# A change to a kernel

A Trainium2 kernel in raw Bass for eight cores. Each change is traced through the code before it is run; then its result is given, and at the end why.

## The inputs

From the reference program:

~~~python
D_MODEL = 1024
BATCH = 8
SEQ = 2048
DEPTH = 1
Q_BLOCK = 128
POOL_WIDTH = D_MODEL // 2
POOL_WINDOWS = (2, 4, 8, 16)
N_POOL_GROUPS = len(POOL_WINDOWS)
POOL_GROUP = POOL_WIDTH // N_POOL_GROUPS
SB_HEAD_DIM = 64
SB_HEADS = (D_MODEL // 2) // SB_HEAD_DIM
SB_WIDTH = SB_HEADS * SB_HEAD_DIM
IN_WIDTH = POOL_WIDTH + 3 * SB_WIDTH
N_BRANCHES = 2
D_FF = 4 * D_MODEL
RMS_EPS = 1e-6
def setup_inputs(seed: int = 0) -> dict:
    key = jax.random.key(seed)
    ks = jax.random.split(key, 20)
    f32 = jnp.float32
    nrm = lambda k, shape, fan_in: jax.random.normal(k, shape, f32) * (fan_in ** -0.5)
    gain = lambda k, n: 1.0 + 0.02 * jax.random.normal(k, (n,), f32)
    return {
        "x": jax.random.normal(ks[0], (BATCH, SEQ, D_MODEL), f32),
        "g_pre_mix": gain(ks[1], D_MODEL),
        "w_in": nrm(ks[2], (D_MODEL, IN_WIDTH), D_MODEL),
        "w_pool_mix": nrm(ks[3], (N_POOL_GROUPS, POOL_GROUP, POOL_GROUP), POOL_GROUP),
        "pool_scale": gain(ks[4], POOL_WIDTH),
        "w_br_pool": nrm(ks[5], (POOL_WIDTH, D_MODEL), POOL_WIDTH),
        "w_br_sb": nrm(ks[6], (SB_WIDTH, D_MODEL), SB_WIDTH),
        "w_gate": nrm(ks[7], (D_MODEL, N_BRANCHES * D_MODEL), D_MODEL),
        "b_gate": 0.01 * jax.random.normal(ks[8], (N_BRANCHES * D_MODEL,), f32),
        "w_out": nrm(ks[9], (D_MODEL, D_MODEL), D_MODEL),
        "g_post_mix": gain(ks[10], D_MODEL),
        "g_pre_mlp": gain(ks[11], D_MODEL),
        "w_up": nrm(ks[12], (D_MODEL, D_FF), D_MODEL),
        "w_down": nrm(ks[13], (D_FF, D_MODEL), D_FF),
        "g_post_mlp": gain(ks[14], D_MODEL),
    }
~~~

## The kernel

This version passes the check below.

~~~python
import numpy as np
import ml_dtypes
from collections import Counter
from contextlib import ExitStack
import concourse.bass as bass
import concourse.mybir as mybir
from concourse.bass_utils import run_bass_kernel_spmd
F32 = mybir.dt.float32
BF16 = mybir.dt.bfloat16
I32 = mybir.dt.int32
AF = mybir.ActivationFunctionType
ALU = mybir.AluOpType
S = 2048
D = 1024
NT = S // 128
NP = 4
EPS = 1e-6
MAGIC = 1597463007.0
WIN = (2, 4, 8, 16)
NB = 3
UNITS = []
def _add(kind, p, n, j=0):
    for i in range(n):
        UNITS.append((kind, p, i, j))
for _p in range(2):
    for _kind in ("T1", "Q", "K", "V"):
        _add(_kind, _p, 4)
for _p in range(2):
    _add("U", _p, 4)
for _p in range(NP):
    for _dc in range(9):
        if _dc < 8:
            UNITS.append(("GA", _p, _dc, 0))
            UNITS.append(("GB", _p, _dc, 0))
        if _p == 0 and _dc in (1, 2):
            _add("PM", _dc - 1, 4)
        if _dc:
            UNITS.append(("BP", _p, _dc - 1, 0))
            UNITS.append(("BS", _p, _dc - 1, 0))
    if _p + 2 < NP:
        _add("T1", _p + 2, 4)
    for _t in range(4):
        _add("O", _p, 2, _t)
    if _p + 2 < NP:
        for _kind in "UQKV":
            _add(_kind, _p + 2, 4)
    _add("T2", _p, 4)
    if _p + 2 < NP:
        _add("PM", _p + 2, 4)
    _add("UP", _p, 32)
    for _half in range(2):
        for _pair in range(2):
            for _j in range(4):
                UNITS.append(("DN", _p, 2 * _pair, 4 * _half + _j))
                UNITS.append(("DN", _p, 2 * _pair + 1, 4 * _half + _j))
AT_U = {u: n for n, u in enumerate(UNITS)}
COST = {"T1": 1.5, "T2": 1.5, "PM": 1, "BP": 4, "BS": 4}
BANK = {}
DONE = {}
ACTS = {}
VECS = {}
RELS = {}
FREED = []
_nd = _na = _nv = _nr = 0
for _u in UNITS:
    _kind, _p, _i, _j = _u
    _first, _last = (_j % 4 == 0, _j % 4 == 3) if _kind == "DN" else (True, True)
    if _first:
        BANK[_u] = len(FREED)
        FREED.append(None)
    else:
        BANK[_u] = BANK[(_kind, _p, _i, _j - 1)]
    if _last:
        _nd += 1
        if _kind in ("BP", "BS", "UP", "O") or (_kind == "DN" and _j == 7):
            _nv += 1
            FREED[BANK[_u]] = ("v", _nv)
        else:
            _na += 1
            FREED[BANK[_u]] = ("a", _na)
        if _kind == "UP":
            _nr += 1
    DONE[_u], ACTS[_u], VECS[_u], RELS[_u] = _nd, _na, _nv, _nr
CHUNKS = []
CHUNK_OF = {}
def _chunk(key, units):
    for u in units:
        CHUNK_OF[u] = len(CHUNKS)
    CHUNKS.append((key, units[-1]))
for _c, _kind in enumerate("QKVU"):
    _chunk(("win", (1, 2, 3, 0)[_c]), [(_kind, p, i, 0) for p in range(2) for i in range(4)])
for _p in range(NP):
    for _dc in range(8):
        _chunk(("g", _dc), [(k, _p, _dc, 0) for k in ("GA", "GB", "BP", "BS")])
    for _dh in range(2):
        _chunk(("o", _dh), [("O", _p, _dh, t) for t in range(4)])
    if _p + 2 < NP:
        for _c, _kind in enumerate("UQKV"):
            _chunk(("win", _c), [(_kind, _p + 2, i, 0) for i in range(4)])
    for _f in range(8):
        _chunk(("up", _f), [("UP", _p, 4 * _f + i, 0) for i in range(4)])
    for _half in range(2):
        for _j in range(4):
            _chunk(("dn", 4 * _half + _j), [("DN", _p, t, 4 * _half + _j) for t in range(4)])
USE = []
_uses = Counter()
for _key, _u in CHUNKS:
    _uses[_key] += 1
    USE.append(_uses[_key])
COPIES = list(_uses)
OPENS = {}
for _u in UNITS:
    if _u in CHUNK_OF:
        OPENS.setdefault(CHUNK_OF[_u], _u)
def store_use(key):
    return 1 if key[0] in ("win", "o") or key[1] % 2 == 0 else 2
def is_cast(m):
    return USE[m] <= store_use(CHUNKS[m][0])
def is_stored(m):
    return USE[m] == store_use(CHUNKS[m][0])
def casts(m):
    return sum(1 for i in range(m % 4, m + 1, 4) if is_cast(i))
STEPS = []
for _p in range(NP):
    for _hp in range(4):
        for _q in range(4):
            for _c in range(_p, -1, -1):
                STEPS.append(dict(p=_p, hp=_hp, q=_q, c=_c, diag=_c == _p, c0=128 * _q if _c == _p else 0,
                                  first=_q == 0 and _c == _p, last=_q == 3 and _c == 0, grp=4 * _p + _hp))
NST = len(STEPS)
NSLOT = NST + 4
END_OF = [max(n for n, t in enumerate(STEPS) if t["p"] == p) for p in range(NP)]
def _slots():
    out = [0] * len(UNITS)
    n = 0
    for lo, hi, first, last in ((("V", 0, 0, 0), ("GB", 0, 1, 0), 0, 21), (("GA", 0, 2, 0), ("DN", 2, 3, 6), 21, NSLOT)):
        a, b = AT_U[lo], AT_U[hi]
        w = [0.3 + (512 - STEPS[k]["c0"]) / 512 if k < NST else 0.5 for k in range(first, last)]
        total, share = sum(COST.get(UNITS[u][0], 8) for u in range(a, b + 1)), sum(w)
        done = got = 0.0
        for u in range(a, b + 1):
            done += COST.get(UNITS[u][0], 8)
            while n < last and (got + w[n - first]) / share <= done / total + 1e-9:
                got += w[n - first]
                n += 1
            out[u] = n
    for u in range(1, len(UNITS)):
        out[u] = max(out[u], out[u - 1])
    return out
SLOTS = _slots()
for _p in range(NP):
    assert SLOTS[AT_U[("BS", _p, 0, 0)] - 1] >= END_OF[_p] + 5, (_p, SLOTS[AT_U[("BS", _p, 0, 0)] - 1], END_OF[_p])
    if _p > 1:
        assert SLOTS[AT_U[("V", _p, 3, 0)]] <= END_OF[_p - 1] + 1
POOL_AT = {}
for _p in range(NP):
    for _k in range(12):
        _at = AT_U[("U", _p, 0, 0)] + (4 + _k // 2 + 2 * _p if _p < 2 else 4 + _k)
        POOL_AT.setdefault(_at, []).append((_p, _k // 3, _k % 3))
def build_nc():
    nc = bass.Bass("TRN2", target_bir_lowering=False)
    def dram_in(name, shape, dt=F32):
        return nc.dram_tensor(name, list(shape), dt, kind="ExternalInput").ap()
    x_d = dram_in("x", [S, D])
    w_d = {"win": dram_in("w_in", [4, 128, 4096]), "g": dram_in("w_gb", [8, 128, 3072]), "o": dram_in("w_out", [2, 128, 4096]),
           "up": dram_in("w_up", [8, 128, 4096]), "dn": dram_in("w_down", [8, 128, 4096])}
    wpm_d = dram_in("w_pool_mix", [4, 128, 128])
    gains_d = dram_in("gains", [4, 128, D])
    pscale_d = dram_in("pscale", [128, 4])
    bgate_d = dram_in("bgate", [128, 16])
    invcnt_d = dram_in("invcnt", [128, 64])
    ident_d = dram_in("ident", [128, 128], BF16)
    msk_d = dram_in("msk", [128, 512])
    out_d = nc.dram_tensor("out", [S, D], F32, kind="ExternalOutput").ap()
    wbf_d = nc.dram_tensor("wbf", [len(COPIES), 128, 4096], BF16).ap()
    es = ExitStack()
    with es:
        def sb(name, shape, dt):
            return es.enter_context(nc.sbuf_tensor(name, list(shape), dt))
        def sem(name):
            return es.enter_context(nc.semaphore(name))
        KT_ = sb("KT", [128, 8192], BF16)
        VV_ = sb("VV", [128, 8192], BF16)
        QT_ = sb("QT", [128, 4096], BF16)
        HT_ = sb("HT", [128, 8192], BF16)
        OT_ = sb("OT", [128, 4096], BF16)
        YP_ = sb("YP", [128, 4096], BF16)
        ATB = sb("ATB", [128, 16384], BF16)
        H2_ = sb("H2", [128, 4096], BF16)
        WS = sb("WS", [128, 16384], BF16)
        RR_ = sb("RR", [128, 2052], F32)
        AA_ = sb("AA", [128, 3072], BF16)
        AS_ = sb("AS", [128, 2048], BF16)
        MSK = sb("MSK", [128, 512], F32)
        GN = sb("GN", [128, 4096], F32)
        X1 = sb("X1", [128, 4096], F32)
        HB = sb("HB", [128, 2048], BF16)
        JK = sb("JK", [128, 1024], BF16)
        IDN = sb("IDN", [128, 128], BF16)
        WPM = sb("WPM", [128, 512], BF16)
        PSC = sb("PSC", [128, 4], F32)
        BGT = sb("BGT", [128, 16], F32)
        ICN = sb("ICN", [128, 64], F32)
        UH = sb("UH", [128, 64], F32)
        ST = sb("ST", [128, 192], F32)
        PZ = [es.enter_context(nc.psum_tensor("pz%d" % i, [128, 512], F32)) for i in range(3)]
        PT = es.enter_context(nc.psum_tensor("pt", [128, 1024], BF16))
        PO = es.enter_context(nc.psum_tensor("po", [128, 512], F32))
        PD = [es.enter_context(nc.psum_tensor("pd%d" % i, [128, 512], F32)) for i in range(NB)]
        KT = KT_[:].rearrange("p (c t) -> p c t", c=4)
        VV = VV_[:].rearrange("p (t e) -> p t e", t=16)
        QT = [QT_[:, i * 2048:(i + 1) * 2048].rearrange("p (c t) -> p c t", c=4) for i in range(2)]
        HT = [HT_[:, i * 4096:(i + 1) * 4096].rearrange("p (k t) -> p k t", k=8) for i in range(2)]
        OT = [OT_[:, i * 2048:(i + 1) * 2048].rearrange("p (c t) -> p c t", c=4) for i in range(2)]
        YP = [YP_[:, i * 2048:(i + 1) * 2048].rearrange("p (c t) -> p c t", c=4) for i in range(2)]
        H2 = H2_[:].rearrange("p (k t) -> p k t", k=8)
        AT = ATB[:].rearrange("p (c t) -> p c t", c=32)
        MT = ATB[:, 0:4096].rearrange("p (c t) -> p c t", c=8)
        ATf, H2f, HBf = ATB[:].bitcast(F32), H2_[:].bitcast(F32), HB[:].bitcast(F32)
        RR = [RR_[:, i * 1026:(i + 1) * 1026].rearrange("p (h n) -> p h n", h=2) for i in range(2)]
        AA = [AA_[:, i * 1024:(i + 1) * 1024].rearrange("p (h n) -> p h n", h=2) for i in range(3)]
        AS = [AS_[:, i * 1024:(i + 1) * 1024].rearrange("p (h n) -> p h n", h=2) for i in range(2)]
        PT3 = PT[:].rearrange("p (h n) -> p h n", h=2)
        HBS = [HB[:, 0:1024], HB[:, 1024:2048]]
        HALF = [HBf[:, 0:512], HBf[:, 512:1024]]
        SIG = [[ATf[:, 2048 + (2 * i + b) * 512:2560 + (2 * i + b) * 512] for b in range(2)] for i in range(2)]
        PRD = [[ATf[:, 4096 + (2 * i + b) * 512:4608 + (2 * i + b) * 512] for b in range(2)] for i in range(2)]
        OS = [ATf[:, 2048 + t * 1024:3072 + t * 1024] for t in range(4)]
        FFS = [H2f[:, t * 512:(t + 1) * 512] for t in range(4)]
        G1, G2, G3, G4 = [GN[:, i * 1024:(i + 1) * 1024] for i in range(4)]
        def x1(t):
            return X1[:, t * 1024:(t + 1) * 1024]
        def xs(i):
            if i < 8:
                return ATf[:, i * 1024:(i + 1) * 1024]
            return ATf[:, 6144 + (i % 4) * 1024:7168 + (i % 4) * 1024] if i % 4 < 2 else H2f[:, (i % 4 - 2) * 1024:(i % 4 - 1) * 1024]
        def plt_of(p):
            return ATB[:, 2048:4096] if p == 1 else ATB[:, 0:2048]
        def upool(p, i):
            if p == 1:
                return X1[:, i * 528:(i + 1) * 528]
            return ATf[:, 6144 + i * 528:6672 + i * 528] if i < 3 else H2f[:, (i - 3) * 528:(i - 2) * 528]
        def bank(u):
            return PD[BANK[u] % NB][:]
        def st(base, i, n=1):
            return ST[:, base + i:base + i + n]
        MS1, MSO, MSP, MSX, MSA, MSB, R1, RO, RX, RD, VA, VB, T16 = 0, 16, 32, 48, 64, 80, 96, 112, 128, 144, 160, 164, 168
        def slot(m):
            return WS[:, (m % 4) * 4096:(m % 4) * 4096 + 4096]
        def wblk(u, b, n=128):
            base = (CHUNK_OF[u] % 4) * 4096 + b * 128
            return WS[:, base:base + n]
        s_idn, s_msk, s_icn, s_psc, s_bgt, s_wpm = sem("idn"), sem("msk"), sem("icn"), sem("psc"), sem("bgt"), sem("wpm")
        s_gain = [sem("gain%d" % i) for i in range(4)]
        s_x = [sem("xin%d" % i) for i in range(NT)]
        s_r = [sem("resid%d" % i) for i in range(4)]
        s_w = [sem("wslot%d" % i) for i in range(4)]
        s_v = [sem("wback%d" % i) for i in range(4)]
        s_c = [sem("wcopy%d" % i) for i in range(len(COPIES))]
        s_out = sem("out")
        dmm, da, dv, rel, dnc = sem("dense_mm"), sem("dense_act"), sem("dense_vec"), sem("relu"), sem("down_chunk")
        sq, hb1, hb6, xa, mt_d, plt, vs = (sem("squares"), sem("h"), sem("h2"), sem("x1"), sem("merged"), sem("pooled"),
                                           sem("vec_chain"))
        dfa, dfb, fin = sem("down_a"), sem("down_b"), sem("final")
        qk_d, sg_d, rc_d, sc_d, su_d = sem("qk"), sem("sig"), sem("carry"), sem("scan"), sem("att")
        tr_d, ev_d, av_d, ot_d = sem("att_tr"), sem("att_ev"), sem("av"), sem("ot")
        order = [("x", i) for i in range(8)]
        for p in range(NP):
            order += [("x", 4 * p + 8 + t) for t in range(4) if p + 2 < NP]
            for t in range(4):
                order += [("o", 4 * p + t), ("p", 4 * p + t)]
            order += [("x1", 4 * p + t) for t in range(4)]
            order += [("da", 4 * p + t) for t in range(4)] + [("db", 4 * p + t) for t in range(4)]
        nsq = {k: i + 1 for i, k in enumerate(order)}
        def freed(e, u):
            if BANK[u] >= NB:
                kind, n = FREED[BANK[u] - NB]
                e.wait_ge(da if kind == "a" else dv, n)
        def released(e, m):
            kind, p, i, j = CHUNKS[m][1]
            if kind == "DN" and j % 4 < 3:
                e.wait_ge(dnc, 6 * p + 3 * (j // 4) + j % 4 + 1)
            else:
                e.wait_ge(dmm, DONE[CHUNKS[m][1]])
        def stored(e, m):
            if is_stored(m):
                e.wait_ge(s_c[COPIES.index(CHUNKS[m][0])], 16)
        def landed(e, m):
            n = casts(m)
            if is_cast(m):
                e.wait_ge(s_w[m % 4], 16 * n)
            else:
                e.wait_ge(s_v[m % 4], 16 * (m // 4 + 1 - n))
        def tensor(e):
            def attend(n):
                if n < NST:
                    t = STEPS[n]
                    p, hp, q, c, c0 = t["p"], t["hp"], t["q"], t["c"], t["c0"]
                    if n == 0 or STEPS[n - 1]["p"] != p:
                        e.wait_ge(da, ACTS[("K", p, 3, 0)])
                    if n:
                        e.wait_ge(sc_d, 2 * n - 1)
                    for hd in range(2):
                        rows = slice(64 * hd, 64 * hd + 64)
                        i = e.matmul(PZ[(2 * n + hd) % 3][:, c0:512], QT[p % 2][rows, hp, q * 128:q * 128 + 128],
                                     KT[rows, hp, c * 512 + c0:c * 512 + 512], start=True, stop=True)
                    i.then_inc(qk_d, 1)
                m = n - 2
                if 0 <= m < NST:
                    t = STEPS[m]
                    e.wait_ge(su_d, m + 1)
                    if m:
                        e.wait_ge(ev_d, m)
                    for hd in range(2):
                        for b in range(t["c0"] // 128, 4):
                            i = e.transpose(PT3[:, hd, b * 128:b * 128 + 128], AA[m % 3][:, hd, b * 128:b * 128 + 128], IDN[:])
                    i.then_inc(tr_d, 1)
                m = n - 3
                if 0 <= m < NST:
                    t = STEPS[m]
                    hp, q, c, b0 = t["hp"], t["q"], t["c"], t["c0"] // 128
                    e.wait_ge(ev_d, m + 1)
                    if t["first"] and t["grp"]:
                        e.wait_ge(ot_d, t["grp"])
                    if t["first"] and t["hp"] == 0:
                        e.wait_ge(da, ACTS[("V", t["p"], 3, 0)])
                    for b in range(b0, 4):
                        for hd in range(2):
                            i = e.matmul(PO[64 * hd:64 * hd + 64, q * 128:q * 128 + 128],
                                         VV[:, 4 * c + b, (2 * hp + hd) * 64:(2 * hp + hd) * 64 + 64],
                                         AS[m % 2][:, hd, b * 128:b * 128 + 128], start=t["first"] and b == b0,
                                         stop=c == 0 and b == 3, skip_group_check=True)
                    i.then_inc(av_d, 1)
            e.wait_ge(s_idn, 16)
            for n, u in enumerate(UNITS):
                kind, p, a, j = u
                if kind != "DN" or j % 4 == 0:
                    freed(e, u)
                if u in CHUNK_OF and OPENS[CHUNK_OF[u]] == u:
                    landed(e, CHUNK_OF[u])
                if kind in ("T1", "T2"):
                    e.wait_ge(hb1 if kind == "T1" else hb6, 4 * p + a + 1)
                    for k in range(8):
                        i = e.transpose(bank(u).bitcast(BF16)[:, k * 128:(k + 1) * 128], HBS[a % 2][:, k * 128:(k + 1) * 128], IDN[:])
                elif kind in ("Q", "K", "U"):
                    e.wait_ge(da, ACTS[("T1", p, 3, 0)])
                    for k in range(8):
                        i = e.matmul(bank(u), wblk(u, 4 * k + a), HT[p % 2][:, k, :], start=k == 0, stop=k == 7)
                elif kind == "V":
                    for k in range(8):
                        i = e.matmul(bank(u), HT[p % 2][:, k, a * 128:(a + 1) * 128], wblk(u, 4 * k, 512), start=k == 0, stop=k == 7)
                elif kind == "PM":
                    if p == 0 and a == 0:
                        e.wait_ge(s_wpm, 16)
                    e.wait_ge(plt, 4 * p + a + 1)
                    i = e.matmul(bank(u), WPM[:, a * 128:(a + 1) * 128], plt_of(p)[:, a * 512:(a + 1) * 512], start=True, stop=True)
                elif kind in ("GA", "GB"):
                    for k in range(8):
                        i = e.matmul(bank(u), wblk(u, (0 if kind == "GA" else 8) + k), HT[p % 2][:, k, :], start=k == 0, stop=k == 7)
                elif kind in ("BP", "BS"):
                    src = YP[p % 2] if kind == "BP" else OT[p % 2]
                    if a == 0 and kind == "BP":
                        e.wait_ge(da, ACTS[("PM", p, 3, 0)])
                    elif a == 0:
                        e.wait_ge(ot_d, 4 * p + 4)
                    for k in range(4):
                        i = e.matmul(bank(u), wblk(u, (16 if kind == "BP" else 20) + k), src[:, k, :], start=k == 0, stop=k == 3)
                elif kind == "O":
                    for k in range(8):
                        if a == 0 and j == 0 and k in (0, 6, 7):
                            e.wait_ge(mt_d, 8 * p + max(6, k + 1))
                        i = e.matmul(bank(u), MT[:, k, j * 128:(j + 1) * 128], wblk(u, 4 * k, 512), start=k == 0, stop=k == 7)
                elif kind == "UP":
                    if a == 0:
                        e.wait_ge(da, ACTS[("T2", p, 3, 0)])
                    for k in range(8):
                        i = e.matmul(bank(u), wblk(u, 8 * (a % 4) + k), H2[:, k, :], start=k == 0, stop=k == 7)
                else:
                    if j < 4 and a == 0:
                        e.wait_ge(dv, VECS[("UP", p, 8 * j + 7, 0)])
                    for f in range(8):
                        i = e.matmul(bank(u), AT[:, 8 * (j % 4) + f, a * 128:(a + 1) * 128], wblk(u, 4 * f, 512),
                                     start=j % 4 == 0 and f == 0, stop=j % 4 == 3 and f == 7)
                if kind != "DN" or j % 4 == 3:
                    i.then_inc(dmm, 1)
                elif a == 3:
                    i.then_inc(dnc, 1)
                for k in range(SLOTS[n - 1] if n else 0, SLOTS[n]):
                    attend(k)
        def scalar(e):
            def square(key, src, dst, junk):
                if nsq[key] > 1:
                    e.wait_ge(sq, nsq[key] - 1)
                e.activation(junk, src, AF.Square, scale=0.5, accum_out=dst).then_inc(sq, 1)
            def square_x(i):
                e.wait_ge(s_x[i], 16)
                square(("x", i), xs(i), st(MS1, i), JK[:])
            def square_x1(p, t):
                e.wait_ge(xa, 4 * p + t + 1)
                square(("x1", 4 * p + t), x1(t), st(MSX, 4 * p + t), JK[:])
            def attend(n):
                m = n - 4
                if 0 <= m < NST and STEPS[m]["last"]:
                    e.wait_ge(av_d, m + 1)
                    e.activation(OT[STEPS[m]["p"] % 2][:, STEPS[m]["hp"], :], PO[:], AF.Copy).then_inc(ot_d, 1)
                if n < NST:
                    c0 = STEPS[n]["c0"]
                    e.wait_ge(qk_d, n + 1)
                    for hd in range(2):
                        z = PZ[(2 * n + hd) % 3][:, c0:512]
                        e.activation(z, z, AF.Sigmoid, scale=-1.0).then_inc(sg_d, 1)
                m = n - 2
                if 0 <= m < NST:
                    c0 = STEPS[m]["c0"]
                    e.wait_ge(tr_d, m + 1)
                    if m >= 2:
                        e.wait_ge(av_d, m - 1)
                    e.activation(AS[m % 2][:, :, c0:512], PT3[:, :, c0:512], AF.Copy).then_inc(ev_d, 1)
            square_x(0)
            square_x(1)
            for n, u in enumerate(UNITS):
                kind, p, a, j = u
                if kind == "T1" and p == 0 and a == 0:
                    square_x(2)
                    square_x(3)
                if kind == "Q" and p == 0:
                    square_x(4 + a)
                if kind == "GA" and 2 <= a < 6 and p + 2 < NP:
                    square_x(4 * p + 8 + a - 2)
                b = UNITS[n - 5]
                if b[0] == "O" and b[1] < 2 and b[2] == 1 and b[3] % 2:
                    square_x1(b[1], b[3] - 1)
                    square_x1(b[1], b[3])
                if kind != "DN" or j % 4 == 3:
                    e.wait_ge(dmm, DONE[u])
                if kind in ("T1", "T2"):
                    dst = HT[p % 2] if kind == "T1" else H2
                    if kind == "T2" and a == 0 and p + 2 < NP:
                        e.wait_ge(plt, 4 * p + 12)
                    e.activation(dst[:, :, a * 128:(a + 1) * 128], bank(u).bitcast(BF16).rearrange("p (k t) -> p k t", k=8),
                                 AF.Copy).then_inc(da, 1)
                elif kind == "Q":
                    e.activation(QT[p % 2][:, a, :], bank(u), AF.Copy, scale=0.125).then_inc(da, 1)
                elif kind == "K":
                    e.activation(KT[:, a, p * 512:(p + 1) * 512], bank(u), AF.Copy).then_inc(da, 1)
                elif kind == "V":
                    e.activation(VV[:, 4 * p + a, :], bank(u), AF.Copy).then_inc(da, 1)
                elif kind == "U":
                    if a == 0:
                        e.wait_ge(hb1, 8 if p < 2 else 4 * p + 4)
                    e.activation(upool(p, a)[:, 0:512], bank(u), AF.Copy).then_inc(da, 1)
                elif kind == "PM":
                    e.activation(YP[p % 2][:, a, :], bank(u), AF.Copy, scale=PSC[:, a:a + 1]).then_inc(da, 1)
                elif kind in ("GA", "GB"):
                    b = 0 if kind == "GA" else 1
                    if p == 0 and a == 0 and b == 0:
                        e.wait_ge(s_psc, 16)
                        e.wait_ge(s_bgt, 16)
                    if a >= 2:
                        e.wait_ge(dv, VECS[("BP" if b == 0 else "BS", p, a - 2, 0)])
                    e.activation(SIG[a % 2][b], bank(u), AF.Sigmoid, bias=BGT[:, 8 * b + a:8 * b + a + 1]).then_inc(da, 1)
                elif kind == "O":
                    square(("o" if a == 0 else "p", 4 * p + j), bank(u), st(MSO if a == 0 else MSP, 4 * p + j), JK[:, 0:512])
                    if a == 1 and j == 3 and p >= 2:
                        for t in range(4):
                            square_x1(p, t)
                elif kind == "UP":
                    if a >= 2:
                        e.wait_ge(dv, VECS[("UP", p, a - 2, 0)])
                    e.activation(HALF[a % 2], bank(u), AF.Relu).then_inc(rel, 1)
                elif kind == "DN" and j == 3:
                    e.activation(FFS[a], bank(u), AF.Copy).then_inc(da, 1)
                    e.wait_ge(da, ACTS[u])
                    square(("da", 4 * p + a), FFS[a], st(MSA, 4 * p + a), JK[:, 0:512])
                elif kind == "DN" and j == 7:
                    square(("db", 4 * p + a), bank(u), st(MSB, 4 * p + a), JK[:, 0:512])
                for k in range(SLOTS[n - 1] if n else 0, SLOTS[n]):
                    attend(k)
        def vector(e):
            k = 0
            def chain(i):
                nonlocal k
                k += 1
                i.then_inc(vs, 1)
                e.wait_ge(vs, k)
            def rsqrt(v, y, w, n):
                chain(e.tensor_scalar(out=y.bitcast(I32), in0=v.bitcast(I32), scalar1=-0.5, scalar2=MAGIC, op0=ALU.mult, op1=ALU.add))
                for c in (-3.0, -12.0):
                    if n == 1:
                        chain(e.tensor_scalar(out=w, in0=y, scalar1=y, scalar2=v, op0=ALU.mult, op1=ALU.mult))
                    else:
                        chain(e.tensor_tensor(out=w, in0=y, in1=y, op=ALU.mult))
                        chain(e.tensor_tensor(out=w, in0=w, in1=v, op=ALU.mult))
                    chain(e.scalar_tensor_tensor(out=y, in0=w, scalar=c, in1=y, op0=ALU.add, op1=ALU.mult))
            def rstd(out, i, n, ms, more=None):
                if more is None:
                    chain(e.tensor_scalar(out=st(VA, 0, n), in0=st(ms, i, n), scalar1=256 * EPS, scalar2=None, op0=ALU.add))
                else:
                    chain(e.scalar_tensor_tensor(out=st(VA, 0, n), in0=st(ms, i, n), scalar=256 * EPS, in1=st(more, i, n),
                                                 op0=ALU.add, op1=ALU.add))
                rsqrt(st(VA, 0, n), st(out, i, n), st(VB, 0, n), n)
            def norm_x(i, stats):
                e.wait_ge(sq, nsq[("x", i + stats - 1 if stats else i)])
                if stats:
                    rstd(R1, i, stats, MS1)
                if i % 4 >= 2 or i in (4, 5):
                    e.wait_ge(dmm, DONE[("T1", (i - 2) // 4, (i - 2) % 4, 0)])
                e.scalar_tensor_tensor(out=HBS[i % 2], in0=xs(i), scalar=st(R1, i), in1=G1, op0=ALU.mult, op1=ALU.mult).then_inc(hb1, 1)
            def norm_x1(p, t):
                if t >= 2:
                    e.wait_ge(dmm, DONE[("T2", p, t - 2, 0)])
                e.scalar_tensor_tensor(out=HBS[t % 2], in0=x1(t), scalar=st(RX, 4 * p + t), in1=G3, op0=ALU.mult,
                                       op1=ALU.mult).then_inc(hb6, 1)
            def rstd_out(p, t):
                e.wait_ge(sq, nsq[("p", 4 * p + t + 1)])
                rstd(RO, 4 * p + t, 2, MSO, MSP)
            def add_out(p, t):
                e.wait_ge(s_r[t], 16 * (p + 1))
                e.wait_ge(dv, VECS[("O", p, 1, t)])
                e.scalar_tensor_tensor(out=x1(t), in0=OS[t], scalar=st(RO, 4 * p + t), in1=x1(t), op0=ALU.mult, op1=ALU.add).then_inc(xa, 1)
            def rstd_x1(p, t):
                e.wait_ge(sq, nsq[("x1", 4 * p + t + 1)])
                rstd(RX, 4 * p + t, 2, MSX)
            def pooling(p, g, part):
                u, sa, sb_ = upool(p, g), upool(p, 4), upool(p, 5)
                out = plt_of(p)[:, g * 512:(g + 1) * 512]
                cv = sb_ if g in (1, 3) else sa
                if part == 0:
                    e.wait_ge(da, ACTS[("U", p, g, 0)])
                    if p == 0 and g == 0:
                        e.wait_ge(hb1, 8)
                        e.wait_ge(s_icn, 16)
                    if p == 0:
                        chain(e.memset(u[:, 512:528], 0.0))
                    else:
                        chain(e.tensor_copy(u[:, 512:528], UH[:, g * 16:(g + 1) * 16]))
                    if p < NP - 1:
                        chain(e.tensor_copy(UH[:, g * 16:(g + 1) * 16], u[:, 0:16]))
                    chain(e.tensor_tensor(out=sa[:, 0:527], in0=u[:, 0:527], in1=u[:, 1:528], op=ALU.add))
                elif part == 1:
                    if g >= 1:
                        chain(e.tensor_tensor(out=sb_[:, 0:525], in0=sa[:, 0:525], in1=sa[:, 2:527], op=ALU.add))
                    if g >= 2:
                        chain(e.tensor_tensor(out=sa[:, 0:521], in0=sb_[:, 0:521], in1=sb_[:, 4:525], op=ALU.add))
                else:
                    if g >= 3:
                        chain(e.tensor_tensor(out=sb_[:, 0:513], in0=sa[:, 0:513], in1=sa[:, 8:521], op=ALU.add))
                    i = e.scalar_tensor_tensor(out=out, in0=cv[:, 0:512], scalar=1.0 / WIN[g], in1=u[:, 0:512], op0=ALU.mult,
                                               op1=ALU.subtract)
                    if p == 0:
                        chain(i)
                        chain(e.tensor_tensor(out=st(T16, 0, 16), in0=cv[:, 496:512], in1=ICN[:, g * 16:(g + 1) * 16], op=ALU.mult))
                        i = e.tensor_tensor(out=out[:, 496:512], in0=st(T16, 0, 16), in1=u[:, 496:512], op=ALU.subtract)
                    i.then_inc(plt, 1)
                    e.wait_ge(plt, 4 * p + g + 1)
            def attend(n):
                if n < NST:
                    t = STEPS[n]
                    c0, r, prev = t["c0"], RR[n % 2], RR[(n - 1) % 2]
                    if n == 0:
                        e.wait_ge(s_msk, 16)
                    if n >= 2:
                        e.wait_ge(su_d, n - 1)
                    if n:
                        e.wait_ge(sc_d, 2 * n)
                    for hd in range(2):
                        e.wait_ge(sg_d, 2 * n + hd + 1)
                        e.tensor_tensor_scan(out=r[:, hd, c0 + 1:513], data0=PZ[(2 * n + hd) % 3][:, c0:512],
                                             data1=MSK[:, 0:512 - c0], initial=1.0 if t["diag"] else prev[:, hd, 512:513],
                                             op0=ALU.mult, op1=ALU.max if t["diag"] else ALU.bypass).then_inc(sc_d, 1)
            e.wait_ge(s_gain[0], 16)
            norm_x(0, 1)
            norm_x(1, 1)
            for n, u in enumerate(UNITS):
                kind, p, a, j = u
                if kind == "T1" and a < 2:
                    norm_x(4 * p + 2 + a, 2 if p == 0 and a == 0 else 0)
                if kind == "Q" and p == 0 and a == 3:
                    norm_x(4, 4)
                    norm_x(5, 0)
                for q, g, part in POOL_AT.get(n, []):
                    pooling(q, g, part)
                for ago, b in ((1, UNITS[n - 1]), (2, UNITS[n - 2]), (3, UNITS[n - 3]), (7, UNITS[n - 7]), (8, UNITS[n - 8])):
                    if b[0] == "O" and b[1] < 2 and b[2] == 1 and b[3] % 2:
                        if ago == 1:
                            rstd_out(b[1], b[3] - 1)
                        elif ago in (2, 3):
                            add_out(b[1], b[3] - 3 + ago)
                        elif ago == 7:
                            rstd_x1(b[1], b[3] - 1)
                        elif b[3] == 1:
                            norm_x1(b[1], 0)
                            norm_x1(b[1], 1)
                if kind in ("BP", "BS"):
                    b = 0 if kind == "BP" else 1
                    e.wait_ge(dmm, DONE[u])
                    e.wait_ge(da, ACTS[("GA" if b == 0 else "GB", p, a, 0)])
                    if a >= 2:
                        e.wait_ge(mt_d, 8 * p + a - 1)
                    e.tensor_tensor(out=PRD[a % 2][b], in0=bank(u), in1=SIG[a % 2][b], op=ALU.mult).then_inc(dv, 1)
                    if b and a == 7 and p + 2 < NP:
                        norm_x(4 * p + 8, 4)
                        norm_x(4 * p + 9, 0)
                elif kind == "O":
                    if p == 0 and j == 0 and a == 0:
                        e.wait_ge(s_gain[1], 16)
                        e.wait_ge(s_gain[2], 16)
                    e.wait_ge(dmm, DONE[u])
                    e.wait_ge(sq, nsq[("o" if a == 0 else "p", 4 * p + j)])
                    e.tensor_tensor(out=OS[j][:, a * 512:(a + 1) * 512], in0=bank(u), in1=G2[:, a * 512:(a + 1) * 512],
                                    op=ALU.mult).then_inc(dv, 1)
                    if p >= 2 and a == 1 and j % 2:
                        rstd_out(p, j - 1)
                        add_out(p, j - 1)
                        add_out(p, j)
                    if p >= 2 and a == 1 and j == 3:
                        rstd_x1(p, 0)
                        norm_x1(p, 0)
                        norm_x1(p, 1)
                        rstd_x1(p, 2)
                elif kind == "T2" and a < 2:
                    norm_x1(p, 2 + a)
                elif kind == "UP":
                    e.wait_ge(dmm, DONE[u])
                    e.wait_ge(rel, RELS[u])
                    e.tensor_tensor(out=AT[:, a, :], in0=bank(u), in1=HALF[a % 2], op=ALU.mult).then_inc(dv, 1)
                elif kind == "DN" and j == 7:
                    i = 4 * p + a
                    e.wait_ge(s_gain[3], 16)
                    e.wait_ge(sq, nsq[("db", i)])
                    rstd(RD, i, 1, MSA, MSB)
                    if a >= 2:
                        e.wait_ge(fin, 2 * i - 2)
                    e.scalar_tensor_tensor(out=HALF[a % 2], in0=bank(u), scalar=st(RD, i), in1=G4[:, 512:1024], op0=ALU.mult,
                                           op1=ALU.mult).then_inc(dv, 1)
                    e.scalar_tensor_tensor(out=FFS[a], in0=FFS[a], scalar=st(RD, i), in1=G4[:, 0:512], op0=ALU.mult,
                                           op1=ALU.mult).then_inc(dfa, 1)
                for m in range(SLOTS[n - 1] if n else 0, SLOTS[n]):
                    attend(m)
        def pool(e):
            def cast(m):
                kind, i = CHUNKS[m][0]
                if m >= 4:
                    released(e, m - 4)
                    stored(e, m - 4)
                e.dma_start(out=slot(m)[:, 0:3072] if kind == "g" else slot(m), in_=w_d[kind][i]).then_inc(s_w[m % 4], 16)
            def first_column(n):
                t = STEPS[n]
                if n >= 2:
                    e.wait_ge(su_d, n - 1)
                if t["diag"]:
                    e.memset(RR[n % 2][:, :, t["c0"]:t["c0"] + 1], 1.0).then_inc(rc_d, 1)
                else:
                    e.tensor_copy(RR[n % 2][:, :, 0:1], RR[(n - 1) % 2][:, :, 512:513]).then_inc(rc_d, 1)
            def attend(n):
                if n < NST:
                    r, c0 = RR[n % 2], STEPS[n]["c0"]
                    e.wait_ge(sc_d, 2 * n + 2)
                    if n + 1 < NST:
                        first_column(n + 1)
                    if n >= 3:
                        e.wait_ge(tr_d, n - 2)
                    e.wait_ge(rc_d, n + 1)
                    e.tensor_tensor(out=AA[n % 3][:, :, c0:512], in0=r[:, :, c0:512], in1=r[:, :, c0 + 1:513],
                                    op=ALU.subtract).then_inc(su_d, 1)
            for m in range(4):
                if m:
                    e.wait_ge(s_x[2 * m + 1], 16)
                cast(m)
            e.dma_start(out=WPM[:].rearrange("p (g d) -> p g d", g=4), in_=wpm_d.rearrange("g p d -> p g d")).then_inc(s_wpm, 16)
            first_column(0)
            for n, u in enumerate(UNITS):
                kind, p, a, j = u
                if kind == "BS":
                    e.wait_ge(dv, VECS[u])
                    e.tensor_tensor(out=MT[:, a, :], in0=PRD[a % 2][0], in1=PRD[a % 2][1], op=ALU.add).then_inc(mt_d, 1)
                elif kind == "DN" and j == 7:
                    e.wait_ge(dv, VECS[u])
                    e.tensor_tensor(out=x1(a)[:, 512:1024], in0=HALF[a % 2], in1=x1(a)[:, 512:1024], op=ALU.add).then_inc(fin, 1)
                    e.wait_ge(dfa, 4 * p + a + 1)
                    e.tensor_tensor(out=x1(a)[:, 0:512], in0=FFS[a], in1=x1(a)[:, 0:512], op=ALU.add).then_inc(fin, 1)
                for k in range(SLOTS[n - 1] if n else 0, SLOTS[n]):
                    attend(k)
                if u in CHUNK_OF and CHUNKS[CHUNK_OF[u]][1] == u:
                    m = CHUNK_OF[u] + 4
                    if m < len(CHUNKS) and is_cast(m):
                        cast(m)
        def sync(e):
            def store(m):
                (kind, i), _ = CHUNKS[m]
                n = 3072 if kind == "g" else 4096
                landed(e, m)
                c = COPIES.index((kind, i))
                e.dma_start(out=wbf_d[c][:, 0:n], in_=slot(m)[:, 0:n]).then_inc(s_c[c], 16)
            def load_x(i):
                e.dma_start(out=xs(i), in_=x_d[i * 128:(i + 1) * 128, :]).then_inc(s_x[i], 16)
            e.dma_start(out=IDN[:], in_=ident_d).then_inc(s_idn, 16)
            for i in range(4):
                load_x(i)
                if i == 0:
                    e.dma_start(out=GN[:, 0:1024], in_=gains_d[0]).then_inc(s_gain[0], 16)
                    e.dma_start(out=PSC[:], in_=pscale_d).then_inc(s_psc, 16)
                    e.dma_start(out=BGT[:], in_=bgate_d).then_inc(s_bgt, 16)
            for i in range(4, 8):
                load_x(i)
            e.dma_start(out=MSK[:], in_=msk_d).then_inc(s_msk, 16)
            e.dma_start(out=ICN[:], in_=invcnt_d).then_inc(s_icn, 16)
            for m in range(len(CHUNKS)):
                (kind, i), last = CHUNKS[m]
                p = last[1]
                if kind == "g" and i == 4 and p + 2 < NP:
                    if p == 0:
                        e.wait_ge(plt, 8)
                    else:
                        e.wait_ge(dmm, DONE[("DN", p - 1, 3, 7)])
                        e.wait_ge(fin, 8 * p)
                    for t in range(4):
                        load_x(4 * p + 8 + t)
                if kind == "g" and i == 5 and p:
                    for t in range(4):
                        e.wait_ge(fin, 8 * p - 6 + 2 * t)
                        e.dma_start(out=out_d[(4 * p - 4 + t) * 128:(4 * p - 3 + t) * 128, :], in_=x1(t)).then_inc(s_out, 16)
                if kind == "g" and i == 7:
                    if p == 0:
                        for b in range(1, 4):
                            e.dma_start(out=GN[:, b * 1024:(b + 1) * 1024], in_=gains_d[b]).then_inc(s_gain[b], 16)
                    else:
                        e.wait_ge(s_out, 64 * p)
                    for t in range(4):
                        e.dma_start(out=x1(t), in_=x_d[(4 * p + t) * 128:(4 * p + t + 1) * 128, :]).then_inc(s_r[t], 16)
                n = 3072 if kind == "g" else 4096
                if not is_cast(m):
                    c = COPIES.index((kind, i))
                    released(e, m - 4)
                    stored(e, m - 4)
                    e.wait_ge(s_c[c], 16)
                    e.dma_start(out=slot(m)[:, 0:n], in_=wbf_d[c][:, 0:n]).then_inc(s_v[m % 4], 16)
                if m and is_stored(m - 1):
                    store(m - 1)
            for t in range(4):
                e.wait_ge(fin, 26 + 2 * t)
                e.dma_start(out=out_d[(12 + t) * 128:(13 + t) * 128, :], in_=x1(t)).then_inc(s_out, 16)
            e.wait_ge(s_out, 16 * NT)
        with nc.Block() as block:
            block.tensor(tensor)
            block.scalar(scalar)
            block.vector(vector)
            block.gpsimd(pool)
            block.sync(sync)
    return nc
_NC_CACHE = {}
def _consts():
    bf = ml_dtypes.bfloat16
    p = np.arange(128)[:, None]
    c = np.arange(128)[None, :]
    ident = (p == c).astype(np.float32).astype(bf)
    msk = np.zeros((128, 512), np.float32)
    msk[:, 0:128] = c <= p
    invcnt = np.zeros((128, 64), np.float32)
    for g, w in enumerate(WIN):
        t = 15 - np.arange(16)
        invcnt[:, g * 16:(g + 1) * 16] = (1.0 / np.minimum(t + 1, w))[None, :]
    return ident, msk, invcnt
def _turn(a):
    return np.ascontiguousarray(a.reshape(NP, 512, D)[:, ::-1].reshape(S, D))
def _columns(w, n):
    k, c = w.shape[0] // 128, w.shape[1] // n
    return np.ascontiguousarray(w.reshape(k, 128, n, c).transpose(2, 1, 0, 3).reshape(n, 128, k * c))
def kernel(x, g_pre_mix, w_in, w_pool_mix, pool_scale, w_br_pool, w_br_sb, w_gate, b_gate,
           w_out, g_post_mix, g_pre_mlp, w_up, w_down, g_post_mlp):
    f = lambda a: np.ascontiguousarray(np.asarray(a, dtype=np.float32))
    x = f(x)
    B = x.shape[0]
    if "main" not in _NC_CACHE:
        _NC_CACHE["main"] = build_nc()
    nc = _NC_CACHE["main"]
    ident, msk, invcnt = _consts()
    gains = np.stack([np.broadcast_to(f(g)[None, :], (128, D)) for g in
                      (g_pre_mix, g_post_mix, g_pre_mlp, g_post_mlp)]).copy()
    pscale = np.ascontiguousarray(f(pool_scale).reshape(4, 128).T)
    bgate = np.ascontiguousarray(f(b_gate).reshape(16, 128).T)
    gate = f(w_gate)
    w_gb = np.concatenate([_columns(gate[:, 0:D], 8), _columns(gate[:, D:], 8), _columns(f(w_br_pool), 8), _columns(f(w_br_sb), 8)],
                          axis=2)
    up = f(w_up).reshape(8, 128, 8, 4, 128).transpose(2, 1, 3, 0, 4).reshape(8, 128, 4096)
    down = f(w_down).reshape(4, 8, 128, 2, 512).transpose(3, 0, 2, 1, 4).reshape(8, 128, 4096)
    shared = {
        "w_in": _columns(f(w_in), 4), "w_gb": np.ascontiguousarray(w_gb), "w_out": _columns(f(w_out), 2),
        "w_up": np.ascontiguousarray(up), "w_down": np.ascontiguousarray(down), "w_pool_mix": f(w_pool_mix),
        "gains": gains, "pscale": pscale, "bgate": bgate, "invcnt": invcnt, "ident": ident, "msk": msk,
    }
    in_maps = [dict(shared, x=_turn(x[b])) for b in range(B)]
    res = run_bass_kernel_spmd(nc, in_maps, core_ids=list(range(B)))
    out = np.stack([_turn(np.asarray(r["out"], dtype=np.float32)) for r in res.results], axis=0)
    return out
~~~

## The check

Each version is built for the chip and then run in the instruction-level simulator with its race detector on. The run must end, and the outputs must be finite and agree with the reference within bounds. A version can fail by a data race, a semaphore race, a deadlock, NaN or inf, wrong values, a read of memory that it has not written, or a refusal by the build. The simulator fills memory that was never written with NaN and refuses most reads of bytes that still belong to an earlier tile.

## Change 1, to the kernel above

~~~diff
--- before.py
+++ after.py
@@ -128,7 +128,10 @@
                 STEPS.append(dict(p=_p, hp=_hp, q=_q, c=_c, diag=_c == _p, c0=128 * _q if _c == _p else 0,
                                   first=_q == 0 and _c == _p, last=_q == 3 and _c == 0, grp=4 * _p + _hp))
 NST = len(STEPS)
-NSLOT = NST + 4
+NSLOT = NST + 5
+TURNED = []
+for _n, _t in enumerate(STEPS):
+    TURNED.append((TURNED[-3] if _n >= 3 else 0) + (32 if _t["c0"] else 16))
 END_OF = [max(n for n, t in enumerate(STEPS) if t["p"] == p) for p in range(NP)]
 def _slots():
     out = [0] * len(UNITS)
@@ -149,7 +152,7 @@
     return out
 SLOTS = _slots()
 for _p in range(NP):
-    assert SLOTS[AT_U[("BS", _p, 0, 0)] - 1] >= END_OF[_p] + 5, (_p, SLOTS[AT_U[("BS", _p, 0, 0)] - 1], END_OF[_p])
+    assert SLOTS[AT_U[("BS", _p, 0, 0)] - 1] >= END_OF[_p] + 6, (_p, SLOTS[AT_U[("BS", _p, 0, 0)] - 1], END_OF[_p])
     if _p > 1:
         assert SLOTS[AT_U[("V", _p, 3, 0)]] <= END_OF[_p - 1] + 1
 POOL_AT = {}
@@ -190,7 +193,7 @@
         WS = sb("WS", [128, 16384], BF16)
         RR_ = sb("RR", [128, 2052], F32)
         AA_ = sb("AA", [128, 3072], BF16)
-        AS_ = sb("AS", [128, 2048], BF16)
+        AS_ = sb("AS", [128, 3072], BF16)
         MSK = sb("MSK", [128, 512], F32)
         GN = sb("GN", [128, 4096], F32)
         X1 = sb("X1", [128, 4096], F32)
@@ -203,8 +206,7 @@
         ICN = sb("ICN", [128, 64], F32)
         UH = sb("UH", [128, 64], F32)
         ST = sb("ST", [128, 192], F32)
-        PZ = [es.enter_context(nc.psum_tensor("pz%d" % i, [128, 512], F32)) for i in range(3)]
-        PT = es.enter_context(nc.psum_tensor("pt", [128, 1024], BF16))
+        PZ = [es.enter_context(nc.psum_tensor("pz%d" % i, [128, 512], F32)) for i in range(4)]
         PO = es.enter_context(nc.psum_tensor("po", [128, 512], F32))
         PD = [es.enter_context(nc.psum_tensor("pd%d" % i, [128, 512], F32)) for i in range(NB)]
         KT = KT_[:].rearrange("p (c t) -> p c t", c=4)
@@ -219,8 +221,7 @@
         ATf, H2f, HBf = ATB[:].bitcast(F32), H2_[:].bitcast(F32), HB[:].bitcast(F32)
         RR = [RR_[:, i * 1026:(i + 1) * 1026].rearrange("p (h n) -> p h n", h=2) for i in range(2)]
         AA = [AA_[:, i * 1024:(i + 1) * 1024].rearrange("p (h n) -> p h n", h=2) for i in range(3)]
-        AS = [AS_[:, i * 1024:(i + 1) * 1024].rearrange("p (h n) -> p h n", h=2) for i in range(2)]
-        PT3 = PT[:].rearrange("p (h n) -> p h n", h=2)
+        AS = [AS_[:, i * 1024:(i + 1) * 1024].rearrange("p (h n) -> p h n", h=2) for i in range(3)]
         HBS = [HB[:, 0:1024], HB[:, 1024:2048]]
         HALF = [HBf[:, 0:512], HBf[:, 512:1024]]
         SIG = [[ATf[:, 2048 + (2 * i + b) * 512:2560 + (2 * i + b) * 512] for b in range(2)] for i in range(2)]
@@ -263,7 +264,8 @@
                                            sem("vec_chain"))
         dfa, dfb, fin = sem("down_a"), sem("down_b"), sem("final")
         qk_d, sg_d, rc_d, sc_d, su_d = sem("qk"), sem("sig"), sem("carry"), sem("scan"), sem("att")
-        tr_d, ev_d, av_d, ot_d = sem("att_tr"), sem("att_ev"), sem("av"), sem("ot")
+        av_d, ot_d = sem("av"), sem("ot")
+        tr_d = [sem("att_tr%d" % i) for i in range(3)]
         order = [("x", i) for i in range(8)]
         for p in range(NP):
             order += [("x", 4 * p + 8 + t) for t in range(4) if p + 2 < NP]
@@ -298,28 +300,18 @@
                     p, hp, q, c, c0 = t["p"], t["hp"], t["q"], t["c"], t["c0"]
                     if n == 0 or STEPS[n - 1]["p"] != p:
                         e.wait_ge(da, ACTS[("K", p, 3, 0)])
-                    if n:
-                        e.wait_ge(sc_d, 2 * n - 1)
+                    if n >= 2:
+                        e.wait_ge(sc_d, 2 * n - 2)
                     for hd in range(2):
                         rows = slice(64 * hd, 64 * hd + 64)
-                        i = e.matmul(PZ[(2 * n + hd) % 3][:, c0:512], QT[p % 2][rows, hp, q * 128:q * 128 + 128],
+                        i = e.matmul(PZ[(2 * n + hd) % 4][:, c0:512], QT[p % 2][rows, hp, q * 128:q * 128 + 128],
                                      KT[rows, hp, c * 512 + c0:c * 512 + 512], start=True, stop=True)
                     i.then_inc(qk_d, 1)
-                m = n - 2
-                if 0 <= m < NST:
-                    t = STEPS[m]
-                    e.wait_ge(su_d, m + 1)
-                    if m:
-                        e.wait_ge(ev_d, m)
-                    for hd in range(2):
-                        for b in range(t["c0"] // 128, 4):
-                            i = e.transpose(PT3[:, hd, b * 128:b * 128 + 128], AA[m % 3][:, hd, b * 128:b * 128 + 128], IDN[:])
-                    i.then_inc(tr_d, 1)
-                m = n - 3
+                m = n - 4
                 if 0 <= m < NST:
                     t = STEPS[m]
                     hp, q, c, b0 = t["hp"], t["q"], t["c"], t["c0"] // 128
-                    e.wait_ge(ev_d, m + 1)
+                    e.wait_ge(tr_d[m % 3], TURNED[m])
                     if t["first"] and t["grp"]:
                         e.wait_ge(ot_d, t["grp"])
                     if t["first"] and t["hp"] == 0:
@@ -328,7 +320,7 @@
                         for hd in range(2):
                             i = e.matmul(PO[64 * hd:64 * hd + 64, q * 128:q * 128 + 128],
                                          VV[:, 4 * c + b, (2 * hp + hd) * 64:(2 * hp + hd) * 64 + 64],
-                                         AS[m % 2][:, hd, b * 128:b * 128 + 128], start=t["first"] and b == b0,
+                                         AS[m % 3][:, hd, b * 128:b * 128 + 128], start=t["first"] and b == b0,
                                          stop=c == 0 and b == 3, skip_group_check=True)
                     i.then_inc(av_d, 1)
             e.wait_ge(s_idn, 16)
@@ -399,7 +391,7 @@
                 e.wait_ge(xa, 4 * p + t + 1)
                 square(("x1", 4 * p + t), x1(t), st(MSX, 4 * p + t), JK[:])
             def attend(n):
-                m = n - 4
+                m = n - 5
                 if 0 <= m < NST and STEPS[m]["last"]:
                     e.wait_ge(av_d, m + 1)
                     e.activation(OT[STEPS[m]["p"] % 2][:, STEPS[m]["hp"], :], PO[:], AF.Copy).then_inc(ot_d, 1)
@@ -407,15 +399,8 @@
                     c0 = STEPS[n]["c0"]
                     e.wait_ge(qk_d, n + 1)
                     for hd in range(2):
-                        z = PZ[(2 * n + hd) % 3][:, c0:512]
+                        z = PZ[(2 * n + hd) % 4][:, c0:512]
                         e.activation(z, z, AF.Sigmoid, scale=-1.0).then_inc(sg_d, 1)
-                m = n - 2
-                if 0 <= m < NST:
-                    c0 = STEPS[m]["c0"]
-                    e.wait_ge(tr_d, m + 1)
-                    if m >= 2:
-                        e.wait_ge(av_d, m - 1)
-                    e.activation(AS[m % 2][:, :, c0:512], PT3[:, :, c0:512], AF.Copy).then_inc(ev_d, 1)
             square_x(0)
             square_x(1)
             for n, u in enumerate(UNITS):
@@ -565,7 +550,7 @@
                         e.wait_ge(sc_d, 2 * n)
                     for hd in range(2):
                         e.wait_ge(sg_d, 2 * n + hd + 1)
-                        e.tensor_tensor_scan(out=r[:, hd, c0 + 1:513], data0=PZ[(2 * n + hd) % 3][:, c0:512],
+                        e.tensor_tensor_scan(out=r[:, hd, c0 + 1:513], data0=PZ[(2 * n + hd) % 4][:, c0:512],
                                              data1=MSK[:, 0:512 - c0], initial=1.0 if t["diag"] else prev[:, hd, 512:513],
                                              op0=ALU.mult, op1=ALU.max if t["diag"] else ALU.bypass).then_inc(sc_d, 1)
             e.wait_ge(s_gain[0], 16)
@@ -659,7 +644,7 @@
                     if n + 1 < NST:
                         first_column(n + 1)
                     if n >= 3:
-                        e.wait_ge(tr_d, n - 2)
+                        e.wait_ge(tr_d[n % 3], TURNED[n - 3])
                     e.wait_ge(rc_d, n + 1)
                     e.tensor_tensor(out=AA[n % 3][:, :, c0:512], in0=r[:, :, c0:512], in1=r[:, :, c0 + 1:513],
                                     op=ALU.subtract).then_inc(su_d, 1)
@@ -705,7 +690,7 @@
                 load_x(i)
             e.dma_start(out=MSK[:], in_=msk_d).then_inc(s_msk, 16)
             e.dma_start(out=ICN[:], in_=invcnt_d).then_inc(s_icn, 16)
-            for m in range(len(CHUNKS)):
+            def feed(m):
                 (kind, i), last = CHUNKS[m]
                 p = last[1]
                 if kind == "g" and i == 4 and p + 2 < NP:
@@ -737,6 +722,27 @@
                     e.dma_start(out=slot(m)[:, 0:n], in_=wbf_d[c][:, 0:n]).then_inc(s_v[m % 4], 16)
                 if m and is_stored(m - 1):
                     store(m - 1)
+            def attend(n):
+                m = n - 1
+                if 0 <= m < NST:
+                    c0 = STEPS[m]["c0"]
+                    e.wait_ge(su_d, m + 1)
+                    if m >= 3:
+                        e.wait_ge(av_d, m - 2)
+                    if c0:
+                        for hd in range(2):
+                            e.dma_start_transpose(AS[m % 3][:, hd, c0:512].rearrange("p (b q) -> p b q", q=128),
+                                                  AA[m % 3][:, hd, c0:512]).then_inc(tr_d[m % 3], 16)
+                    else:
+                        e.dma_start_transpose(AS_[:, m % 3 * 1024:m % 3 * 1024 + 1024].rearrange("p (b q) -> p b q", q=128),
+                                              AA_[:, m % 3 * 1024:m % 3 * 1024 + 1024]).then_inc(tr_d[m % 3], 16)
+            for m in range(4):
+                feed(m)
+            for n, u in enumerate(UNITS):
+                for k in range(SLOTS[n - 1] if n else 0, SLOTS[n]):
+                    attend(k)
+                if u in CHUNK_OF and CHUNKS[CHUNK_OF[u]][1] == u and CHUNK_OF[u] + 4 < len(CHUNKS):
+                    feed(CHUNK_OF[u] + 4)
             for t in range(4):
                 e.wait_ge(fin, 26 + 2 * t)
                 e.dma_start(out=out_d[(12 + t) * 128:(13 + t) * 128, :], in_=x1(t)).then_inc(s_out, 16)
~~~

### Trace

1. The hunks, in order.
- `NSLOT` becomes `NST + 5`; `TURNED` is a running total per residue mod 3.
- The assert bound moves from +5 to +6.
- `AS_` grows to 3072 columns, three buffers.
- `PZ` goes from three banks to four; `PT` is removed, as is the `PT3` view.
- `tr_d` becomes three semaphores; `ev_d` goes.
- Tensor: the QK wait is `sc_d >= 2n-2`, the PE transposes go, and AV lags by 4 and waits on `tr_d[m % 3]`.
- Scalar: the OT copy lags by 5, the sigmoid uses bank mod 4, and the AS copy goes.
- Vector: the scan reads bank mod 4.
- Pool: the AA wait moves to `tr_d[n % 3]`.
- Sync: the chunk loop becomes `feed(m)`, interleaved by unit with `attend`, which issues DMA transposes AA to AS.

2. Space. PSUM holds 4 PZ + PO + 3 PD = 8 banks of 2 KiB, which exactly fills the eight.
SBUF per partition: KT, VV, QT, HT, OT, YP, ATB, H2, WS total 147456 bytes. AA and AS add 12288, MSK 2048, GN 16384, X1 16384, HB 4096, JK 2048, WPM 1024, giving 201728. RR 8208, IDN 256, PSC 16, BGT 64, ICN 256, UH 256, ST 768 add 9824. The sum is 211552. The Trainium skill's SBUF page gives about 208 KiB usable, so about 1,200 bytes remain. It fits, narrowly.

3. Do the build asserts hold? There are 16+32+48+64 = 160 steps, so NSLOT = 165. For p=0, END is 15 and 21 is needed; the first range finishes 21 slots at GB(0,1), before BP(0,0). Equality satisfies `>=`.
Second range: unit cost is 876 for the p=0 part, 912 for p=1, 758 for p=2, total 2546. Slot weight is 29.85 (rest of p1) + 56.4 + 77.2 + 2.5 = 165.95.
Before BS(1,0) the cost is 912, hence weight 59.4; 53 slots need 36.1. Before BS(2,0) the cost is 1824, weight 118.9; 101 slots need 92.5. For p=3 all 165 are already out.
The other assert: V(2,3) at cost 354 gives weight 23.1, under the 29.85 of slot 48. V(3,3) at 1266 gives 82.5, under 86.25. The asserts hold.

4. Can QK overwrite a PZ bank still in use? Step n writes banks 2n mod 4 and 2n+1 mod 4: n=0 uses 0,1; n=1 uses 2,3; n=2 uses 0,1 and waits `sc_d >= 2`, both scans of step 0; n=159 waits 316, the scans through step 157. Each scan waits on `sg_d`, so the sigmoid is behind it too. Scalar and vector work on other banks than the step being written. This closes.

5. TURNED against the increments. The issue code adds 32 when `c0` is nonzero (two DMAs of 16) and 16 otherwise; `TURNED` uses the same test. Steps 0,1,2,3 of p=0 have c0 = 0,128,256,384: values 16, 32, 32, 48. Slot 0 after step 3 is 16+32 = 48, as required.
The two DMAs on one semaphore are waited on only at their joint total, so the partial-count hazard in the Trainium skill's DMA page does not arise inside a step.
Could step m+3 increment before a waiter on step m has passed? Sync's step m+3 waits `av_d >= m+1`, which tensor increments after its own wait for step m. It also waits `su_d >= m+4`, set after pool's wait `tr_d[n % 3], TURNED[n - 3]` with n=m+3. Both waiters are behind the next increment, so no semaphore race is found.

6. AA and AS ownership. The DMA reads AA[m%3] after `su_d >= m+1`; pool rewrites it at m+3 after the transpose total. The DMA writes AS[m%3] after `av_d >= m-2`, meaning AV of step m-3 has ended: m=3 waits 1, m=159 waits 157. AV reads AS only after `tr_d`. AV reads blocks from `b0`, exactly the columns from `c0` written, so nothing unwritten is read.

7. Transpose content. With c0=0 the input is [128,1024] and the output view is [128, 8, 128], block b being hd*4+b; each block transposes into the same columns the PE wrote before. With c0=384 each head has [128,128] into [128,1,128]. Data are bf16, 128 partitions, offsets multiples of 256 bytes, destination SBUF, issued from SP: the limits of the DMA page are met. All transposes come from SP alone, so the two-stream corruption does not apply, and no remote writes occur. The Trainium skill does not describe this builder call's 3-D form, which leaves some doubt.

8. Does the interleaved sync queue deadlock? `feed(0..3)` runs first; its stores wait on pool casts that need only early `s_x` loads, already issued. Afterwards, `feed(m+4)` runs at the last unit of chunk m, the same unit where pool casts.
Loads wait `released(m-4)`, work already issued by tensor at that unit. A cast of M needs `s_c` of M-4, whose store is issued in `feed(M-3)`, at the end of chunk M-7. The store's landed wait concerns chunk M-1 when feeding M, cast at the end of chunk M-5. Both are earlier.
At g4 of p=0 (fed at BS(0,0)) sync waits `plt >= 8`; p=1 pooling ends at U(1,0)+11, the last PM unit, before BP(0,0). Loads x8..11 then precede the scalar's `square_x` at GA(0,2). For p=1 the waits concern DN and `fin` of p=0, long earlier. Feed of g5 at BS(p,1) and g7 at BS(p,3) wait on the same finished work.

9. Slot cycle. Tensor slot n runs AV of n-4, needing the sync transpose of slot n-3, which needs pool slot n-4. Pool slot n needs the transpose of n-3, issued at sync slot n-2. Sync slot n needs AV of step n-4, at tensor slot n. Every need points to the same or a lower slot, and the mutual case resolves: tensor slot n asks sync slot n-3 only.
OT: the last step m has AV at slot m+4, scalar copies at slot m+5, and tensor's next first AV at slot m+5 waits `ot_d`; the copy stands first in scalar's slot, needing only slot m+4. Final slot 164 lets step 159 be copied.

10. Removed waits. `ev_d` and scalar's AS copy vanish together with PT. PO's start is still guarded by `ot_d`, and its copy by `av_d`. The V guard for p=0 remains on the first AV, at slot 4.

11. Weighing. No step produced a fault. The riskiest access is the SP transpose writing AS, closed by `e.wait_ge(av_d, m - 2)` before it and `e.wait_ge(tr_d[m % 3], TURNED[m])` after. What doubt is left rests on the transpose operand form and the thin SBUF margin. The forecast is a pass.

Verdict before the run: it passes the check (chance of passing: 77 in 100).

### Result

The version passed the check. It also gave the right result on a Trainium2 chip.

## Why change 1 passed

A near version failed with a semaphore race:

~~~text
SemaphoreRace: PE (I-287) waits for semaphore $189 att_tr >= 16, which can be met by SP (I-11851) (incremented it to 16) and also by SP (I-11857) (incremented it to 80): on hardware the wait may pass after either.
~~~

From that version to this one:

~~~diff
--- before.py
+++ after.py
@@ -131,6 +131,6 @@
 NSLOT = NST + 5
 TURNED = []
-for _t in STEPS:
-    TURNED.append((TURNED[-1] if TURNED else 0) + (32 if _t["c0"] else 16))
+for _n, _t in enumerate(STEPS):
+    TURNED.append((TURNED[-3] if _n >= 3 else 0) + (32 if _t["c0"] else 16))
 END_OF = [max(n for n, t in enumerate(STEPS) if t["p"] == p) for p in range(NP)]
 def _slots():
@@ -265,5 +265,6 @@
         dfa, dfb, fin = sem("down_a"), sem("down_b"), sem("final")
         qk_d, sg_d, rc_d, sc_d, su_d = sem("qk"), sem("sig"), sem("carry"), sem("scan"), sem("att")
-        tr_d, av_d, ot_d = sem("att_tr"), sem("av"), sem("ot")
+        av_d, ot_d = sem("av"), sem("ot")
+        tr_d = [sem("att_tr%d" % i) for i in range(3)]
         order = [("x", i) for i in range(8)]
         for p in range(NP):
@@ -311,5 +312,5 @@
                     t = STEPS[m]
                     hp, q, c, b0 = t["hp"], t["q"], t["c"], t["c0"] // 128
-                    e.wait_ge(tr_d, TURNED[m])
+                    e.wait_ge(tr_d[m % 3], TURNED[m])
                     if t["first"] and t["grp"]:
                         e.wait_ge(ot_d, t["grp"])
@@ -644,5 +645,5 @@
                         first_column(n + 1)
                     if n >= 3:
-                        e.wait_ge(tr_d, TURNED[n - 3])
+                        e.wait_ge(tr_d[n % 3], TURNED[n - 3])
                     e.wait_ge(rc_d, n + 1)
                     e.tensor_tensor(out=AA[n % 3][:, :, c0:512], in0=r[:, :, c0:512], in1=r[:, :, c0 + 1:513],
@@ -732,8 +733,8 @@
                         for hd in range(2):
                             e.dma_start_transpose(AS[m % 3][:, hd, c0:512].rearrange("p (b q) -> p b q", q=128),
-                                                  AA[m % 3][:, hd, c0:512]).then_inc(tr_d, 16)
+                                                  AA[m % 3][:, hd, c0:512]).then_inc(tr_d[m % 3], 16)
                     else:
                         e.dma_start_transpose(AS_[:, m % 3 * 1024:m % 3 * 1024 + 1024].rearrange("p (b q) -> p b q", q=128),
-                                              AA_[:, m % 3 * 1024:m % 3 * 1024 + 1024]).then_inc(tr_d, 16)
+                                              AA_[:, m % 3 * 1024:m % 3 * 1024 + 1024]).then_inc(tr_d[m % 3], 16)
             for m in range(4):
                 feed(m)
~~~

The likeliest break is how completed transposes are counted. Sync issues the transposes of steps 0, 1 and 2 with nothing between them that waits for an earlier one to land: `if m >= 3:` guards the `av_d` wait, and pool's `tr_d` wait also starts at `n >= 3`. With c0 = 0, 128 and 256 they add 16, 32 and 32.

In the near version all three went to one `att_tr`, so its totals ran 16, 48, 80. The message names that pair: PE's wait for 16 can be met by the increment to 16 or by the one to 80, which fits step 2's second transpose.

Here `tr_d[m % 3]` gives each in-flight slot its own semaphore, and `TURNED[-3]` keeps a separate running sum per slot: 16, 32, 32, then 48 for step 3. Slot 0 is next raised by step 3. Before that, sync waits `av_d >= 1`, which follows PE's wait, and `su_d >= 4`, which follows pool's wait `tr_d[n % 3], TURNED[n - 3]`. Both waiters are past.

The two transposes of one step may share a semaphore because only their joint total is waited for. The rule is the Trainium skill's DMA page: one semaphore per in-flight slot. The message shows the checker refusing an increment that is ordered neither after the wait nor after the increments the wait counted.

The trace in hindsight. The forecast was right. Step 5 decided it: it computed 16, 32, 32, 48 and showed that step m+3 raises a slot only after `av_d >= m+1` and `su_d >= m+4`, which lie behind both waiters. Recounted, these hold, as do the 211552 bytes of step 2, the slot weights of step 3 and the slot cycle of step 9. One clause of step 8 is inexact: for p >= 1 the feed of g7 waits `s_out`, the landing of the output stores that sync itself issued at g5, and not DN or `fin`. Those stores are already issued by then, so its conclusion stands. The result settles the two doubts left open in steps 2 and 7: the build accepted the thin SBUF margin and the 3-D operand of `e.dma_start_transpose`, and the values came out right in the simulator and on the chip. The near version on a chip: not run.

To carry over. When work moves to DMAs of which several steps may be in flight, check that each in-flight slot has its own semaphore whose waited totals count only that slot (or that the slots which share one are waited for only at their joint total), and that the next increment is ordered after every earlier waiter or after the increments that waiter counted.
